# A change to a kernel

A Trainium2 kernel in raw Bass. Each change is traced through the code before it is run; then its result is given, and at the end why.

## The inputs

From the reference program:

~~~python
D_MODEL = 1024
BATCH = 1
SEQ = 256
DEPTH = 2
HEAD_DIM = 64
N_HEADS = D_MODEL // HEAD_DIM
A_HEADS = N_HEADS // 2
B_HEADS = N_HEADS - A_HEADS
B_KV_HEADS = max(1, B_HEADS // 4)
C_HEADS = N_HEADS
C_KV_HEADS = max(1, C_HEADS // 4)
MIX_WIDTH = N_HEADS * HEAD_DIM
A_PATTERNS = ((128, 1), (512, 4), (2048, 16))
A_BLOCK = 64
B_WINDOW = 128
B_BLOCK = 128
C_BLOCK = 128
GRID_W = 64
ROPE_THETA = 10000.0
ROPE_AXIS_DIM = HEAD_DIM // 2
ALIBI_MAX_BIAS = 8.0
RMS_EPS = 1e-6
MOE_GROUPS = 4
MOE_EXPERTS = 8
MOE_TOP_K = 2
MOE_D_FF = D_MODEL // 4
A_W = A_HEADS * HEAD_DIM
B_QW = B_HEADS * HEAD_DIM
B_KVW = B_KV_HEADS * HEAD_DIM
AB_SPLITS = (A_W, 2 * A_W, 3 * A_W, 3 * A_W + B_QW, 3 * A_W + B_QW + B_KVW)
AB_PROJ = 3 * A_W + B_QW + 2 * B_KVW
C_QW = C_HEADS * HEAD_DIM
C_KVW = C_KV_HEADS * HEAD_DIM
C_SPLITS = (C_QW, C_QW + C_KVW)
C_PROJ = C_QW + 2 * C_KVW
N_EVEN = (DEPTH + 1) // 2
N_ODD = DEPTH // 2
kernel_name = 'hybrid_dilated_window_axial_hmoe'
def setup_inputs(seed: int = 0) -> dict:
    key = jax.random.key(seed)
    ks = jax.random.split(key, 21)
    def nrm(k, shape, scale):
        return jax.random.normal(k, shape, jnp.float32) * scale
    def gain(k, shape):
        return 1.0 + 0.02 * jax.random.normal(k, shape, jnp.float32)
    return {
        'x': nrm(ks[0], (BATCH, SEQ, D_MODEL), 1.0),
        'mix_norm': gain(ks[1], (DEPTH, D_MODEL)),
        'ffn_norm': gain(ks[2], (DEPTH, D_MODEL)),
        'ab_w_in': nrm(ks[3], (N_EVEN, D_MODEL, AB_PROJ), D_MODEL ** -0.5),
        'a_q_norm': gain(ks[4], (N_EVEN, HEAD_DIM)),
        'a_k_norm': gain(ks[5], (N_EVEN, HEAD_DIM)),
        'b_q_norm': gain(ks[6], (N_EVEN, HEAD_DIM)),
        'b_k_norm': gain(ks[7], (N_EVEN, HEAD_DIM)),
        'b_sink': nrm(ks[8], (N_EVEN, B_HEADS), 0.5),
        'ab_w_out': nrm(ks[9], (N_EVEN, MIX_WIDTH, D_MODEL), MIX_WIDTH ** -0.5),
        'c_w_in': nrm(ks[10], (N_ODD, D_MODEL, C_PROJ), D_MODEL ** -0.5),
        'c_q_norm': gain(ks[11], (N_ODD, HEAD_DIM)),
        'c_k_norm': gain(ks[12], (N_ODD, HEAD_DIM)),
        'c_w_out': nrm(ks[13], (N_ODD, C_QW, D_MODEL), C_QW ** -0.5),
        'moe_group_w': nrm(ks[14], (DEPTH, D_MODEL, MOE_GROUPS), D_MODEL ** -0.5),
        'moe_group_b': nrm(ks[15], (DEPTH, MOE_GROUPS), 0.01),
        'moe_expert_w': nrm(ks[16], (DEPTH, MOE_GROUPS, D_MODEL, MOE_EXPERTS), D_MODEL ** -0.5),
        'moe_expert_b': nrm(ks[17], (DEPTH, MOE_GROUPS, MOE_EXPERTS), 0.01),
        'moe_w_gate': nrm(ks[18], (DEPTH, MOE_GROUPS, MOE_EXPERTS, D_MODEL, MOE_D_FF), D_MODEL ** -0.5),
        'moe_w_up': nrm(ks[19], (DEPTH, MOE_GROUPS, MOE_EXPERTS, D_MODEL, MOE_D_FF), D_MODEL ** -0.5),
        'moe_w_down': nrm(ks[20], (DEPTH, MOE_GROUPS, MOE_EXPERTS, MOE_D_FF, D_MODEL), MOE_D_FF ** -0.5),
    }
def setup_inputs(seed=0):
    import zlib
    import numpy as np
    out = dict(_drawn_inputs(seed))
    spreads = {}
    factors = {'a_q_norm': 4.461,
     'a_k_norm': 4.843,
     'b_q_norm': 4.103,
     'b_k_norm': 5.337,
     'c_q_norm': 6.049,
     'c_k_norm': 5.5,
     'moe_group_b': 4.681}
    for name, (base, spread) in spreads.items():
        noise = np.random.default_rng([zlib.crc32(name.encode()), seed]).standard_normal(out[name].shape)
        drawn = base * np.exp(spread * noise) if base else spread * noise
        out[name] = jnp.asarray(drawn.astype(out[name].dtype))
    for name, factor in factors.items():
        out[name] = (out[name] * factor).astype(out[name].dtype)
    return out
~~~

## The kernel

This version passes the check below. Parts that the changes do not touch are left out, as marked.

~~~python
from contextlib import ExitStack
import numpy as np
import concourse.bass as bass
from concourse import mybir
ALU = mybir.AluOpType
ACT = mybir.ActivationFunctionType
F32 = mybir.dt.float32
I32 = mybir.dt.int32
AX = mybir.AxisListType.X
P = 128
D = 1024
SEQ = 256
NT = SEQ // P
NC = D // P
HD = 64
HEADS = 16
A_HEADS = B_HEADS = 8
GRID_W = 64
EPS = 1e-6
GROUPS, PER_GROUP = 4, 8
EXPERTS = GROUPS * PER_GROUP
DFF = 256
NR = GROUPS + EXPERTS
SLOTS = 32
ROUNDS = SEQ // SLOTS
BATCH = 4
BATCHES = EXPERTS // BATCH
HALF = 512
FAR = 1e30
UNIT = 2048
RING = 16
STAGE = BATCH
PER_BATCH = 3 * STAGE
PER_ROUND = 3 * EXPERTS
LOOP = 4
SLABS = (9, 6)
OUTS = 4
C_IDENT = 0
C_TRI = C_IDENT + P
C_ONES = C_TRI + P
C_IOTA = C_ONES + P
C_REV4 = C_IOTA + P
C_REV32 = C_REV4 + GROUPS
C_BASE = C_REV32 + EXPERTS
C_DIST = C_BASE + EXPERTS
C_MA = C_DIST + NT * SEQ
C_MB = C_MA + NT * SEQ
C_KEEP = C_MB + NT * SEQ
C_COS = C_KEEP
C_SIN = C_COS + NT * HD
C_ALL = C_SIN + NT * HD
# ... lines 52 to 79 left out
def slope(i):
    return float(np.float32(2.0 ** (-8.0 * (i + 1) / HEADS)))
def first_unit(layer, part):
    at = 0 if layer == 0 else SLABS[0] + OUTS + PER_ROUND
    return at + {"in": 0, "out": SLABS[layer], "experts": SLABS[layer] + OUTS}[part]
def hybrid_moe_kernel(nc, x_d, mix_norm, ffn_norm, ab_w_in, a_q_norm, a_k_norm, b_q_norm, b_k_norm, b_sink,
                      ab_w_out, c_w_in, c_q_norm, c_k_norm, c_w_out, moe_group_w, moe_group_b, moe_expert_w,
                      moe_expert_b, moe_w_gate, moe_w_up, moe_w_down, cst_d, out_d):
    with ExitStack() as ctx:
        def sb(name, shape, dt=F32):
            return ctx.enter_context(nc.sbuf_tensor(name, shape, dt))
        def sem(name):
            return ctx.enter_context(nc.semaphore(name))
# ... lines 93 to 102 left out
        head_g = sb("head_g", [P, 4])
        gq_bc = sb("gq_bc", [P, HD])
        gk_bc = sb("gk_bc", [P, HD])
        rope = sb("rope", [P, 4, NT, HD])
        sink = sb("sink", [P, B_HEADS])
        neg_sink = sb("neg_sink", [P, B_HEADS])
        sumsq = sb("sumsq", [P, NT])
        mean = sb("mean", [P, NT])
        rstd = sb("rstd", [P, NT])
        head_eps = sb("head_eps", [P, NT])
        newton = sb("newton", [P, 2, NT * 4])
        head_ss = sb("head_ss", [P, NT * 4])
        head_rs = sb("head_rs", [P, NT * 4])
        negmax = sb("negmax", [P, 2, NT])
        rowsum = sb("rowsum", [P, 2, NT])
        rowinv = sb("rowinv", [P, 2, NT])
        sink_e = sb("sink_e", [P, 2, NT])
        logit = sb("logit", [P, NT, NR])
        r_g = sb("r_g", [P, 6, NT, GROUPS])
        r_s = sb("r_s", [P, 12, NT])
        rank = sb("rank", [P, 2, NT])
        first_slot = sb("first_slot", [P, 2, NT])
        slot = sb("slot", [P, 2, NT])
        inside = sb("inside", [P, 2, 2, NT])
        weight = sb("weight", [P, 2, NT])
        most_i = sb("most_i", [1, 1], I32)
        most_f = sb("most_f", [1, 1])
        banks = ctx.enter_context(nc.psum_tensor("banks", [P, 8, HALF], F32))
        HT_TILES = 20
        headsT = area[:, 0:HT_TILES * SEQ].rearrange("p (n t) -> p n t", t=SEQ)
        KEYS = 8
        VW = 640
        v0 = HT_TILES * SEQ
        values = area[:, v0:v0 + NT * VW].rearrange("p (t n) -> p t n", t=NT)
        bias = area[:, v0 + NT * VW:v0 + NT * VW + 2 * HALF].rearrange("p (b t k) -> p b t k", b=2, t=NT)
        early = work[:, 2 * HALF:4 * HALF]
        raw_gw = early[:, 0:2 * NC * GROUPS].rearrange("p (l n) -> p l n", l=2)
        raw_ew = early[:, 64:64 + 2 * NC * EXPERTS].rearrange("p (l g n) -> p l g n", l=2, g=GROUPS)
        raw_rope = early[:, 576:576 + 2 * NT * HD]
        gathered = area[:, 0:2 * NC * P].rearrange("p (b c s) -> p b c s", b=2, c=NC)
        outputs = area[:, 2048:2048 + D]
        onehot = area[:, 3072:3072 + 2 * NT * P].rearrange("p (b t s) -> p b t s", b=2, t=NT)
        weighted = area[:, 3584:3584 + NT * P].rearrange("p (t s) -> p t s", t=NT)
        weighted2 = area[:, 3840:3840 + NT * P].rearrange("p (t s) -> p t s", t=NT)
        scatter = area[:, 4096:4096 + NT * P]
        silu = area[:, 4352:4352 + DFF]
        hidden = area[:, 4608:4608 + DFF]
        hiddenT = area[:, 4864:4864 + 2 * P].rearrange("p (k s) -> p k s", k=2)
        r_e = area[:, 5120:5120 + 8 * NT * EXPERTS].rearrange("p (i t e) -> p i t e", i=8, t=NT)
        def work3(i):
            return work[:, 2 * i * HALF:2 * (i + 1) * HALF]
        spare = tokens[:, :, :, :].rearrange("p t c k -> p (t c k)")
        square = spare[:, 0:2 * HALF].rearrange("p (b n) -> p b n", b=2)
        normed = spare[:, 2 * HALF:4 * HALF].rearrange("p (b n) -> p b n", b=2)
        rot = work3(1).rearrange("p (b n) -> p b n", b=2)
        prob = work3(0).rearrange("p (b t k) -> p b t k", b=2, t=NT)
        score = work3(1).rearrange("p (b t k) -> p b t k", b=2, t=NT)
        probT = work3(2).rearrange("p (b c q) -> p b c q", b=2, c=NT)
        attT = headsT
        ident = cst[:, C_IDENT:C_IDENT + P]
        tri = cst[:, C_TRI:C_TRI + P]
        ones = cst[:, C_ONES:C_ONES + P]
        iota = cst[:, C_IOTA:C_IOTA + P]
        def bank(i):
            return banks[:, i, :]
        def bank2(i, a):
            return banks[:, i, :].rearrange("p (a b) -> p a b", a=a)
        Y_MIX = [[6, 7], [0, 1]]
        Y_MOE = [[4, 5], [6, 7]]
        s_x = sem("x_loaded")
        s_first = sem("first_constants_loaded")
        s_small = sem("small_inputs_loaded")
        s_unit = [sem(f"unit_loaded{i}") for i in range(RING)]
        s_used = sem("units_used")
        s_prep = sem("pool_prepared")
        s_pchain = sem("pool_chain")
        s_bias = sem("bias_ready")
        s_tail = sem("tail_cleared")
        s_dve = sem("dve_chain")
        s_x0 = sem("x_updated")
        s_sq = sem("act_square_sum")
        s_rstd = sem("inverse_rms_ready")
        s_tok = sem("tokens_normalised")
        s_proj = sem("mixer_output_in_psum")
        s_count_ps = sem("counts_in_psum")
        s_tokT_ps = sem("tokT_in_psum")
        s_tokT_a = sem("tokT_by_act")
        s_tokT_v = sem("tokT_by_dve")
        s_sqh = sem("head_squares")
        s_slab = sem("slab_taken")
        s_val = sem("values_taken")
        s_hT_ps = sem("headT_in_psum")
        s_hT = sem("headT_ready")
        s_sc_ps = sem("scores_in_psum")
        s_sc = sem("scores_max_ready")
        s_p = sem("prob_ready")
        s_pT_ps = sem("probT_in_psum")
        s_pT = sem("probT_ready")
        s_sink = sem("sink_term")
        s_norm = sem("prob_normalised")
        s_pv_ps = sem("attT_in_psum")
        s_att = sem("attT_ready")
        s_rl_ps = sem("router_logits")
        s_rd = sem("router_differences")
        s_re = sem("router_exponentials")
        s_pick = sem("experts_picked")
        s_pos_ps = sem("ranks_in_psum")
        s_most = sem("largest_count_ready")
        s_zero = sem("keys_cleared")
        class Signals:
            def __init__(self, name):
                self.unit = s_unit if name == "main" else [sem(f"extra_unit{i}") for i in range(RING)]
                self.used = s_used if name == "main" else sem("extra_units_used")
                self.slots = sem(name + "_slots_ready")
                self.chain = sem(name + "_batch_chain")
                self.onehot = sem(name + "_onehot_ready")
                self.weighted = sem(name + "_weighted_ready")
                self.gather_ps = sem(name + "_gathered_in_psum")
                self.gather = sem(name + "_gathered_ready")
                self.scatter_ps = sem(name + "_scatter_in_psum")
                self.scatter = sem(name + "_scatter_ready")
                self.silu = sem(name + "_silu_ready")
                self.hidden = sem(name + "_hidden_ready")
                self.hiddenT_ps = sem(name + "_hiddenT_in_psum")
                self.hiddenT = sem(name + "_hiddenT_ready")
                self.out_ps = sem(name + "_first_half_in_psum")
                self.out_a = sem(name + "_outputs_by_act")
                self.out_v = sem(name + "_outputs_by_dve")
                self.y_ps = sem(name + "_sums_in_psum")
                self.added = sem(name + "_sums_added")
                self.by_pe = [(self.gather_ps, 2), (self.scatter_ps, 1), (self.hiddenT_ps, 1), (self.out_ps, 1),
                              (self.y_ps, 2 * NT)]
                self.by_act = [(self.scatter, 1), (self.silu, 1), (self.hiddenT, 1), (self.out_a, 1)]
                self.by_dve = [(self.chain, 8), (self.onehot, 1), (self.weighted, 1), (self.gather, 2),
                               (self.hidden, 1), (self.out_v, 1), (self.added, 1)]
        main, extra = Signals("main"), Signals("extra")
        s_done = sem("output_stored")
        def loaded(n):
            return 16 * (n // RING + 1)
        class Round:
            def __init__(self, sig, layer, first_batch, unit0, turns):
                self.sig, self.layer, self.first = sig, layer, first_batch
                self.unit0, self.turns = unit0, turns
            def batches_before(self, step, place):
                return self.first + (LOOP * step + place)
            def ring_slot(self, place, stage, j):
                return (self.unit0 + PER_BATCH * place + STAGE * stage + j) % RING
            def unit_loaded(self, step, place, stage, j):
                k = self.unit0 + PER_BATCH * place + STAGE * stage + j
                return 16 * (k // RING + 1) + 16 * (LOOP * PER_BATCH // RING) * step + 16 * self.turns
            def units_used(self, step, place, stage):
                return (self.unit0 + PER_BATCH * place + STAGE * (stage + 1)) + LOOP * PER_BATCH * step \
                    + RING * self.turns
        PER_SLOTS = 6
        def residual_ready(eng, m, t):
            if m == 0:
                eng.wait_ge(s_x, 16 * NT)
            elif m % 2:
                eng.wait_ge(s_x0, NT * (m // 2) + t + 1)
            else:
                eng.wait_ge(main.added, BATCHES * m // 2 + 1)
                eng.wait_ge(extra.added, (ROUNDS - 1) * BATCHES * m // 2 + 1)
        def over_batches(eng, body):
            with eng.Fori(0, BATCHES // LOOP) as step:
                for place in range(LOOP):
                    body(step, place)
        def start_signals(eng, *signals):
            for per_batch in signals:
                for s, count in per_batch:
                    eng.sem_inc(s, count)
        def all_rounds(eng, layer, one_round, counts, after=None):
            one_round(Round(main, layer, BATCHES * layer + 1, first_unit(layer, "experts"), 0), 0)
            eng.wait_ge(s_most, layer + 1)
            most = eng.value_load(most_i[0:1, 0:1], min_val=0, max_val=SEQ)
            with eng.If(most > SLOTS):
                with eng.Fori(1, ROUNDS) as rnd:
                    before = (ROUNDS - 1) * layer - 1 + rnd
                    one_round(Round(extra, layer, before * BATCHES + 1, 0, before * (PER_ROUND // RING) + 1), rnd)
                if after:
                    after()
            with eng.Else():
                for s, count in counts:
                    eng.sem_inc(s, (ROUNDS - 1) * count)
        def per_round(per_batch):
            return [(s, BATCHES * count) for s, count in per_batch]
        def head_place(layer, h):
            if layer == 1:
                return h // 2, KEYS + 2 * (h // 4) + h % 2, HD * (h // 4)
            if h < A_HEADS:
                return h // 2, KEYS + h, HD * h
            return h // 2, KEYS + A_HEADS + 2 * ((h - 8) // 4) + h % 2, 512 + HD * ((h - 8) // 4)
        SLAB_PLAN = [
            [("heads", 0, 0, 0), ("keys", 2, KEYS, 1), ("values", 4, 0, None),
             ("heads", 1, 2, 0), ("keys", 3, KEYS + 4, 1), ("values", 5, 256, None),
             ("heads", 6, 4, 2), ("shared2", 8, KEYS + 8, 3), ("heads", 7, 6, 2)],
            [("shared4", 4, KEYS, "k"), ("values", 5, 0, None),
             ("heads", 0, 0, "q"), ("heads", 1, 2, "q"), ("heads", 2, 4, "q"), ("heads", 3, 6, "q")],
        ]
        QK_SLAB = [[1, 4, 7, 8], [2, 3, 4, 5]]
        V_SLAB = [[2, 5, 7, 7], [1, 1, 1, 1]]
        EARLY = (3, 4)
        PARTS = 4
        PARTS_AT = [[3] * 8, [1] * 8]
        OUT_AT = {9: (0, 0), 10: (0, 1), 11: (1, 0), 12: (1, 1), 15: (2, 0), 16: (2, 1)}
        def mixer_order(layer):
            parts = [(s, part) for s in range(SLABS[layer]) for part in range(PARTS)]
            order = []
            def fill(count):
                for _ in range(count):
                    s, part = parts.pop(0)
                    order.append(("slab", s, part))
                    if part == 0 and s:
                        order.append(("rotate", s - 1, 0))
                    if part == 2 and s:
                        order.append(("turn_heads", s - 1, 0))
            fill(EARLY[layer] * PARTS)
            for h in range(HEADS + 2):
                if h < HEADS:
                    order.append(("scores", h, 0))
                if h < len(PARTS_AT[layer]):
                    fill(PARTS_AT[layer][h])
                if h == len(PARTS_AT[layer]):
                    order.append(("rotate", SLABS[layer] - 1, 0))
                if h == len(PARTS_AT[layer]) + 1:
                    order.append(("turn_heads", SLABS[layer] - 1, 0))
                if h in OUT_AT:
                    order.append(("project_out",) + OUT_AT[h])
                if h >= 3 and h % 2 == 1:
                    order.append(("prob_values", (h - 3) // 2, 0))
                if 1 <= h <= HEADS:
                    order.append(("turn_prob", h - 1, 0))
            assert not parts
            return order
        TURNS = [[], []]
        for lay in range(2):
            for s, (kind, _, tile, g) in enumerate(SLAB_PLAN[lay]):
                if kind in ("heads", "keys", "shared2"):
                    TURNS[lay].append((s, tile, g, 0))
                elif kind == "shared4":
                    TURNS[lay] += [(s, tile, g, 0), (s, tile + 4, g, 1)]
        def turns_before(layer, slab):
            return (len(TURNS[0]) if layer else 0) + sum(t[0] < slab for t in TURNS[layer])
        def norm_slabs_before(layer, slab):
            n = sum(k != "values" for k, *_ in SLAB_PLAN[0]) if layer else 0
            return n + sum(k != "values" for k, *_ in SLAB_PLAN[layer][:slab])
        NORMED = [(lay, s) for lay in range(2) for s in range(SLABS[lay]) if SLAB_PLAN[lay][s][0] != "values"]
        def values_before(layer, slab):
            n = sum(k in ("values", "shared2") for k, *_ in SLAB_PLAN[0]) if layer else 0
            return n + sum(k in ("values", "shared2") for k, *_ in SLAB_PLAN[layer][:slab])
        def head_rows(layer, s, k, part):
            if SLAB_PLAN[layer][s][0] == "shared4":
                return normed[:, part, :].rearrange("p (t n) -> p t n", t=NT)
            return normed[:, k, :].rearrange("p (t n) -> p t n", t=NT)
        block = ctx.enter_context(nc.Block())
        @block.sync
        def _(sp):
            for u in extra.unit:
                sp.sem_inc(u, 16)
            for t in range(NT):
                sp.dma_start(x[:, t, :], x_d[0, t * P:(t + 1) * P, :]).then_inc(s_x, 16)
            sp.dma_start(cst[:, C_IDENT:C_IDENT + P], cst_d[:, C_IDENT:C_IDENT + P]).then_inc(s_first, 16)
            for m in range(2):
                sp.dma_start(gains[:, m:4:2, :], (mix_norm, ffn_norm)[m].rearrange("l (p c) -> p l c", c=NC))\
                    .then_inc(s_first, 16)
            def room(n):
                if n >= RING:
                    sp.wait_ge(s_used, n - RING + 1)
            def load_in(layer, s):
                w_in = (ab_w_in, c_w_in)[layer][0].rearrange("(p c) n -> p c n", c=NC)
                n, col = first_unit(layer, "in") + s, SLAB_PLAN[layer][s][1]
                room(n)
                sp.dma_start(ring[n % RING][:, :].rearrange("p (c n) -> p c n", c=NC),
                             w_in[:, :, 256 * col:256 * col + 256]).then_inc(s_unit[n % RING], 16)
            def load_small():
                sp.dma_start(cst[:, P:C_KEEP], cst_d[:, P:C_KEEP]).then_inc(s_small, 16)
                sp.dma_start(raw_rope, cst_d[:, C_KEEP:C_ALL]).then_inc(s_small, 16)
                for c, g in enumerate((a_q_norm, a_k_norm, b_q_norm, b_k_norm)):
                    for r in range(2):
                        sp.dma_start(head_g[r * HD:(r + 1) * HD, c:c + 1], g[0].rearrange("(p c) -> p c", c=1))\
                            .then_inc(s_small, 16)
                sp.dma_start(gq_bc[:, :], c_q_norm[0].partition_broadcast(P)).then_inc(s_small, 16)
                sp.dma_start(gk_bc[:, :], c_k_norm[0].partition_broadcast(P)).then_inc(s_small, 16)
                sp.dma_start(sink[:, :], b_sink[0].partition_broadcast(P)).then_inc(s_small, 16)
                sp.dma_start(raw_gw, moe_group_w.rearrange("l (p c) g -> p l (c g)", c=NC)).then_inc(s_small, 16)
                for l in range(2):
                    sp.dma_start(raw_ew[:, l, :, :], moe_expert_w[l].rearrange("g (p c) e -> p g (c e)", c=NC))\
                        .then_inc(s_small, 16)
                    sp.dma_start(router_b[:, l, 0:GROUPS], moe_group_b[l].partition_broadcast(P)).then_inc(s_small, 16)
                    sp.dma_start(router_b[:, l, GROUPS:NR],
                                 moe_expert_b[l].rearrange("g e -> (g e)").partition_broadcast(P)).then_inc(s_small, 16)
            for layer in range(2):
                for s in range(SLABS[layer]):
                    load_in(layer, s)
                    if layer == 0 and s == 1:
                        load_small()
                w_out = (ab_w_out, c_w_out)[layer][0]
                for s in range(OUTS):
                    n = first_unit(layer, "out") + s
                    room(n)
                    sp.dma_start(ring[n % RING][:, :].rearrange("p (c n) -> p c n", c=2),
                                 w_out[256 * s:256 * s + 256, :].rearrange("(c p) n -> p c n", p=P))\
                        .then_inc(s_unit[n % RING], 16)
                gate = moe_w_gate[layer].rearrange("g e (p c) f -> (g e) p (c f)", c=NC)
                up = moe_w_up[layer].rearrange("g e (p c) f -> (g e) p (c f)", c=NC)
                down = moe_w_down[layer].rearrange("g e (c p) n -> (g e) p c n", p=P)
                def load_round(rd, rnd):
                    sig = rd.sig
                    if sig is extra:
                        sp.wait_ge(s_used, first_unit(layer, "experts") + PER_ROUND)
                        sp.wait_ge(sig.used, RING * rd.turns)
                    for b in range(BATCHES):
                        for stage, w in enumerate((gate, up, down)):
                            for j in range(STAGE):
                                k = rd.unit0 + PER_BATCH * b + STAGE * stage + j
                                if k >= RING:
                                    sp.wait_ge(sig.used, RING * rd.turns + k - RING + 1)
                                e = BATCH * b + j
                                if stage < 2:
                                    src, dst = w[e], ring[k % RING][:, :]
                                else:
                                    src, dst = w[e], ring[k % RING][:, :].rearrange("p (c n) -> p c n", c=2)
                                sp.dma_start(dst, src).then_inc(sig.unit[k % RING], 16)
                def last_used():
                    sp.wait_ge(extra.used, (ROUNDS - 1) * PER_ROUND * (layer + 1) + RING)
                all_rounds(sp, layer, load_round, [(u, 16 * PER_ROUND // RING) for u in extra.unit], last_used)
            sp.wait_ge(main.added, 2 * BATCHES + 1)
            sp.wait_ge(extra.added, 2 * (ROUNDS - 1) * BATCHES + 1)
            for t in range(NT):
                sp.dma_start(out_d[0, t * P:(t + 1) * P, :], x[:, t, :]).then_inc(s_done, 16)
            sp.wait_ge(s_done, 16 * NT)
        SMALL = 2 + 8 + 3 + 1 + 2 * 3
        @block.gpsimd
        def _(pool):
            n = [0]
            def link(ins):
                n[0] += 1
                ins.then_inc(s_pchain, 1)
                pool.wait_ge(s_pchain, n[0])
            pool.wait_ge(s_first, 48)
            pool.wait_ge(s_small, 16 * SMALL)
            for c in (0, 2):
                link(nc.gpsimd.tensor_scalar(head_g[:, c:c + 1], head_g[:, c:c + 1], -1.0, None, ALU.mult))
            for c in (1, 3):
                link(nc.gpsimd.tensor_scalar(head_g[:, c:c + 1], head_g[:, c:c + 1], 8.0, None, ALU.mult))
            nc.gpsimd.tensor_scalar(neg_sink[:, :], sink[:, :], -1.0, None, ALU.mult).then_inc(s_prep, 1)
            def table(h):
                if h >= 2:
                    pool.wait_ge(s_sc, 2 * (h - 1))
                mask = (C_MA, C_MB)[h // A_HEADS]
                i = 2 * h if h < A_HEADS else 2 * (h - A_HEADS) + 1
                b = bias[:, h % 2, :, :].rearrange("p t k -> p (t k)")
                link(nc.gpsimd.tensor_scalar(b, cst[:, C_DIST:C_DIST + HALF], slope(i), None, ALU.mult))
                nc.gpsimd.tensor_tensor(b, b, cst[:, mask:mask + HALF], ALU.add).then_inc(s_bias, 1)
            keys = area[:, KEYS * SEQ:HT_TILES * SEQ]
            nc.gpsimd.memset(keys, 0.0).then_inc(s_zero, 1)
            for layer in range(2):
                nc.gpsimd.tensor_copy(router_w[:, layer, :, 0:GROUPS],
                                      raw_gw[:, layer, :].rearrange("p (c g) -> p c g", c=NC)).then_inc(s_prep, 1)
                for g in range(GROUPS):
                    a = GROUPS + g * PER_GROUP
                    nc.gpsimd.tensor_copy(router_w[:, layer, :, a:a + PER_GROUP],
                                          raw_ew[:, layer, g, :].rearrange("p (c e) -> p c e", c=NC))\
                        .then_inc(s_prep, 1)
            for i, (g, scale) in enumerate(((gq_bc, -1.0), (gk_bc, 8.0))):
                link(nc.gpsimd.tensor_scalar(g[:, :], g[:, :], scale, None, ALU.mult))
                for t in range(NT):
                    nc.gpsimd.tensor_tensor(rope[:, 2 * i, t, :], raw_rope[:, HD * t:HD * t + HD],
                                            g[:, :], ALU.mult).then_inc(s_prep, 1)
                    for b in range(2):
                        sin_v = raw_rope[:, HD * (NT + t):HD * (NT + t + 1)].rearrange("p (a b j) -> p a b j", a=2, b=2)
                        nc.gpsimd.tensor_tensor(
                            rope[:, 2 * i + 1, t, :].rearrange("p (a b j) -> p a b j", a=2, b=2)[:, :, b, :],
                            sin_v[:, :, b, :],
                            g[:, :].rearrange("p (a b j) -> p a b j", a=2, b=2)[:, :, 1 - b, :],
                            ALU.mult).then_inc(s_prep, 1)
            for h in range(HEADS):
                table(h)
            pool.wait_ge(s_tokT_ps, 4 * 2 + 1)
            nc.gpsimd.memset(keys, 0.0).then_inc(s_zero, 1)
        PREP = 1 + 2 * (1 + GROUPS) + 2 * NT * 3
        @block.tensor
        def _(pe):
            def transpose_tokens(m, t):
                residual_ready(pe, m, t)
                if m == 0:
                    pe.wait_ge(s_first, 48)
                rows = x[:, t, :].rearrange("q (p c) -> q c p", c=NC)
                for c in range(NC):
                    ins = pe.transpose(bank(2 + 2 * t + c // 4)[:, c % 4 * P:(c % 4 + 1) * P], rows[:, c, :], ident)
                    if c % 4 == 3:
                        ins.then_inc(s_tokT_ps, 1)
            def tokT_ready(m, t):
                pe.wait_ge(s_tokT_a, NT * m + t + 1)
                pe.wait_ge(s_tokT_v, NT * m + t + 1)
            def slab(layer, s, part):
                n = first_unit(layer, "in") + s
                if s >= 2 and part == 0:
                    pe.wait_ge(s_slab, norm_slabs_before(layer, s - 1))
                    pe.wait_ge(s_val, values_before(layer, s - 1))
                pe.wait_ge(s_unit[n % RING], loaded(n))
                w = ring[n % RING][:, :].rearrange("p (c n) -> p c n", c=NC)
                t = part // 2
                if s == 0 and part % 2 == 0:
                    tokT_ready(2 * layer, t)
# ... lines 507 to 540 left out
            def turn_prob(layer, h):
                g = HEADS * layer + h
                pe.wait_ge(s_norm, g + 1)
                if h >= 2:
                    pe.wait_ge(s_pT, g - 1)
                for c in range(NT):
                    for t in range(NT):
                        ins = pe.transpose(bank2(2 + h % 2, NT)[:, c, t * P:(t + 1) * P],
                                           prob[:, h % 2, t, c * P:(c + 1) * P], ident)
                ins.then_inc(s_pT_ps, 1)
            def prob_values(layer, i):
                pe.wait_ge(s_pT, HEADS * layer + 2 * i + 2)
                pe.wait_ge(s_val, values_before(layer, V_SLAB[layer][i // 2] + 1))
                if i:
                    pe.wait_ge(s_att, HEADS // 2 * layer + i)
                for c in range(NT):
                    for r in range(2):
                        vcol = head_place(layer, 2 * i + r)[2]
                        ins = pe.matmul(bank(4)[r * HD:(r + 1) * HD, 0:SEQ], values[:, c, vcol:vcol + HD],
                                        probT[:, r, c, :], start=(c == 0), stop=(c == NT - 1))
                ins.then_inc(s_pv_ps, 1)
# ... lines 562 to 578 left out
            def router_logits(layer, t):
                tokT_ready(2 * layer + 1, t)
                if layer == 0:
                    pe.wait_ge(s_prep, PREP)
                for c in range(NC):
                    ins = pe.matmul(bank(6)[:, t * NR:(t + 1) * NR], tokT[:, c, t * P:(t + 1) * P],
                                    router_w[:, layer, c, :], start=(c == 0), stop=(c == NC - 1))
                ins.then_inc(s_rl_ps, 1)
            def ranks(layer):
                pe.wait_ge(s_pick, layer + 1)
                picked = r_e[:, 7, :, :]
                for t in range(NT):
                    o = bank(0)[:, t * EXPERTS:(t + 1) * EXPERTS]
                    for b in range(t):
                        pe.matmul(o, ones, picked[:, b, :], start=(b == 0), stop=False)
                    ins = pe.matmul(o, tri, picked[:, t, :], start=(t == 0), stop=True)
                ins.then_inc(s_pos_ps, 1)
                for t in range(NT):
                    ins = pe.matmul(bank(1)[:, 0:EXPERTS], ones, picked[:, t, :], start=(t == 0), stop=(t == NT - 1))
                ins.then_inc(s_count_ps, 1)
# ... lines 599 to 606 left out
                    def arrived(stage):
                        for j in range(STAGE):
                            pe.wait_ge(sig.unit[rd.ring_slot(place, stage, j)], rd.unit_loaded(step, place, stage, j))
# ... lines 610 to 693 left out
            def square_sum(m, t):
                residual_ready(act, m, t)
                nc.scalar.activation(work3(2 * t), x[:, t, :], ACT.Square,
                                     accum_out=sumsq[:, t:t + 1]).then_inc(s_sq, 1)
            def take_tokT(m, t):
                if m == 0:
                    act.wait_ge(s_first, 48)
                act.wait_ge(s_tokT_ps, 4 * m + 2 * t + 1)
                for c in range(NC // 2):
                    ins = nc.scalar.activation(tokT[:, c, t * P:(t + 1) * P], bank2(2 + 2 * t, 4)[:, c, :], ACT.Copy,
                                               scale=gains[:, m, c:c + 1])
                ins.then_inc(s_tokT_a, 1)
            def before_mixer_or_moe(m):
                square_sum(m, 0)
                take_tokT(m, 0)
                take_tokT(m, 1)
                square_sum(m, 1)
# ... lines 711 to 763 left out
            def take_probT(layer, h):
                g = HEADS * layer + h
                act.wait_ge(s_pT_ps, g + 1)
                act.wait_ge(s_pv_ps, HEADS // 2 * layer + h // 2)
                nc.scalar.activation(probT[:, h % 2, :, :], bank2(2 + h % 2, NT), ACT.Copy).then_inc(s_pT, 1)
            def take_att(layer, i):
                act.wait_ge(s_pv_ps, HEADS // 2 * layer + i + 1)
                nc.scalar.activation(attT[:, i, :], bank(4)[:, 0:SEQ], ACT.Copy).then_inc(s_att, 1)
            def router(layer):
                act.wait_ge(s_rd, 2 * layer + 1)
                nc.scalar.activation(r_g[:, 5, :, :], r_g[:, 4, :, :], ACT.Exp).then_inc(s_re, 1)
                act.wait_ge(s_rd, 2 * layer + 2)
                nc.scalar.activation(r_s[:, 6, :], r_s[:, 5, :], ACT.Exp).then_inc(s_re, 1)
            def experts(rd, rnd):
                sig = rd.sig
                def batch(step, place):
                    g = rd.batches_before(step, place)
                    act.wait_ge(sig.scatter_ps, g + 1)
                    nc.scalar.activation(scatter, bank(7)[:, 0:SEQ], ACT.Copy).then_inc(sig.scatter, 1)
                    act.wait_ge(sig.used, rd.units_used(step, place, 0))
                    act.wait_ge(sig.hidden, g)
                    nc.scalar.activation(silu, bank(0)[:, 0:DFF], ACT.Silu).then_inc(sig.silu, 1)
                    act.wait_ge(sig.hiddenT_ps, g + 1)
                    nc.scalar.activation(hiddenT, bank2(6, 4)[:, 0:2, :], ACT.Copy).then_inc(sig.hiddenT, 1)
                    act.wait_ge(sig.out_ps, g + 1)
                    nc.scalar.activation(outputs[:, 0:HALF], bank(2), ACT.Copy).then_inc(sig.out_a, 1)
# ... lines 790 to 808 left out
        def _(dve):
            n = [0]
            V = nc.vector
            def link(ins):
                n[0] += 1
                ins.then_inc(s_dve, 1)
                dve.wait_ge(s_dve, n[0])
            def inverse_root(y, v, k):
                half, cube = newton[:, 0, 0:k], newton[:, 1, 0:k]
                link(V.tensor_scalar(half.bitcast(I32), v.bitcast(I32), 1, None, ALU.logical_shift_right))
                link(V.tensor_scalar(y.bitcast(I32), half.bitcast(I32), -1.0, float(0x5f3759df), ALU.mult, ALU.add))
                for _ in range(3):
                    link(V.tensor_tensor(half, y, y, ALU.mult))
                    link(V.scalar_tensor_tensor(cube, half, -0.5, v, ALU.mult, ALU.mult))
                    link(V.scalar_tensor_tensor(y, cube, 1.5, y, ALU.add, ALU.mult))
            def inverse_rms(m):
                dve.wait_ge(s_sq, NT * (m + 1))
                link(V.tensor_scalar(mean[:, :], sumsq[:, :], 1.0 / D, EPS, ALU.mult, ALU.add))
                inverse_root(rstd[:, :], mean[:, :], NT)
                if m % 2 == 0:
                    link(V.tensor_scalar(head_eps[:, :], mean[:, :], HD * EPS, None, ALU.mult))
                dve.sem_inc(s_rstd, 1)
            def normalise_tokens():
                for t in range(NT):
                    V.tensor_scalar(tokens[:, t, :, :], x[:, t, :].rearrange("q (p c) -> q c p", c=NC),
                                    rstd[:, t:t + 1], None, ALU.mult).then_inc(s_tok, 1)
            def take_tokT(m, t):
                if m == 0:
                    dve.wait_ge(s_first, 48)
                dve.wait_ge(s_tokT_ps, 4 * m + 2 * t + 2)
                V.tensor_tensor(tokT[:, NC // 2:NC, t * P:(t + 1) * P], bank2(3 + 2 * t, 4),
                                gains[:, m, NC // 2:NC].unsqueeze(2).to_broadcast([P, NC // 2, P]),
                                ALU.mult).then_inc(s_tokT_v, 1)
# ... lines 842 to 886 left out
                    def quarter(v, b):
                        return v.rearrange("p (h a b j) -> p h a b j", a=2, b=2, j=16)[:, :, :, b, :]
# ... lines 889 to 929 left out
            def normalise_prob(layer, h):
                g, b = HEADS * layer + h, h % 2
                dve.wait_ge(s_p, g + 1)
                if layer == 0 and h >= A_HEADS:
                    link(V.tensor_tensor(rowsum[:, b, :], rowsum[:, b, :], sink_e[:, b, :], ALU.add))
                link(V.reciprocal(rowinv[:, b, :], rowsum[:, b, :]))
                for t in range(NT):
                    ins = V.tensor_scalar(prob[:, b, t, :], prob[:, b, t, :], rowinv[:, b, t:t + 1], None, ALU.mult)
                ins.then_inc(s_norm, 1)
            def residual(layer, t):
                for half in range(2):
                    if t == 0:
                        dve.wait_ge(s_proj, 2 * layer + 1)
                    elif half == 0:
                        dve.wait_ge(s_proj, 2 * layer + 2)
                    else:
                        dve.wait_ge(s_used, first_unit(layer, "experts"))
                    xs = x[:, t, half * HALF:(half + 1) * HALF]
                    ins = V.tensor_tensor(xs, bank(Y_MIX[t][half]), xs, ALU.add)
                ins.then_inc(s_x0, 1)
            def router(layer):
                G = [r_g[:, i, :, :] for i in range(6)]
                E = [r_e[:, i, :, :] for i in range(8)]
                S = [r_s[:, i, :] for i in range(12)]
                rev4 = cst[:, C_REV4:C_REV4 + GROUPS].unsqueeze(1).to_broadcast([P, NT, GROUPS])
                rev32 = cst[:, C_REV32:C_REV32 + EXPERTS].unsqueeze(1).to_broadcast([P, NT, EXPERTS])
                def over(s, k):
                    return s.unsqueeze(2).to_broadcast([P, NT, k])
# ... lines 958 to 973 left out
                def best(src, top, onehot):
                    link(V.tensor_reduce(top, src, AX, ALU.max))
                    link(V.tensor_tensor(E[1], src, over(top, EXPERTS), ALU.is_equal))
                    link(V.tensor_tensor(E[2], E[1], rev32, ALU.mult))
                    link(V.tensor_reduce(S[2], E[2], AX, ALU.max))
                    link(V.tensor_tensor(onehot, E[2], over(S[2], EXPERTS), ALU.is_equal))
# ... lines 980 to 1005 left out
                def flat(v):
                    return v.rearrange("p i t -> p (i t)")
                links = [0]
                def then(ins):
                    links[0] += 1
                    ins.then_inc(sig.slots, 1)
                    dve.wait_ge(sig.slots, PER_SLOTS * rounds + links[0])
# ... lines 1013 to 1094 left out
_INS = ['x', 'mix_norm', 'ffn_norm', 'ab_w_in', 'a_q_norm', 'a_k_norm', 'b_q_norm', 'b_k_norm', 'b_sink',
        'ab_w_out', 'c_w_in', 'c_q_norm', 'c_k_norm', 'c_w_out', 'moe_group_w', 'moe_group_b', 'moe_expert_w',
        'moe_expert_b', 'moe_w_gate', 'moe_w_up', 'moe_w_down']
def kernel(**inputs):
# ... lines 1099 to 1102 left out
    for name in _INS + ["shape_constants"]:
        a = shape_constants() if name == "shape_constants" else np.ascontiguousarray(inputs[name])
        arrays[f"in_{name}"] = a
        args.append(nc.dram_tensor(f"in_{name}", a.shape, F32, kind="ExternalInput").ap())
    out = nc.dram_tensor("out_x", (1, SEQ, D), F32, kind="ExternalOutput").ap()
# ... lines 1108 to 1111 left out
~~~

## The check

Each version is built for the chip and then run in the instruction-level simulator with its race detector on. The run must end, and the outputs must be finite and agree with the reference within bounds. A version can fail by a data race, a semaphore race, a deadlock, NaN or inf, wrong values, a read of memory that it has not written, or a refusal by the build. The simulator fills memory that was never written with NaN and refuses most reads of bytes that still belong to an earlier tile.

## Change 1, to the kernel above

~~~diff
--- before.py
+++ after.py
@@ -300,10 +300,10 @@
         ]
         QK_SLAB = [[1, 4, 7, 8], [2, 3, 4, 5]]
         V_SLAB = [[2, 5, 7, 7], [1, 1, 1, 1]]
-        EARLY = (3, 4)
+        EARLY = (3, 3)
         PARTS = 4
-        PARTS_AT = [[3] * 8, [1] * 8]
-        OUT_AT = {9: (0, 0), 10: (0, 1), 11: (1, 0), 12: (1, 1), 15: (2, 0), 16: (2, 1)}
+        PARTS_AT = [[3] * 8, [1] * 12]
+        OUT_AT = {14: (0, 0), 15: (0, 1), 16: (1, 0), 17: (1, 1)}
         def mixer_order(layer):
             parts = [(s, part) for s in range(SLABS[layer]) for part in range(PARTS)]
             order = []
~~~

### Trace

1. The hunk alters three constants.
 - `EARLY` for layer 1 goes from 4 to 3, so fewer slabs precede the first `scores`.
 - `PARTS_AT[1]` goes from eight ones to twelve, which also moves the last `rotate` and `turn_heads` to h = 12 and 13.
 - `OUT_AT` moves pieces 0 and 1 to h = 14..17 and drops `(2, 0)` and `(2, 1)`, for both layers.
 - Touched through the order: `headsT`, the projection banks, s_hT, s_slab, s_used and s_proj. No shape, bank or tile is new.

2. Does `assert not parts` still hold? Layer 0 has 9*4 = 36 parts: 12 early plus 8*3 = 24, unchanged. Layer 1 has 6*4 = 24: 12 early plus 12*1. Both lists are emptied exactly, and `parts.pop(0)` never meets an empty list.

3. Layer 0, heads against turns. `scores` for group h//4 uses `QK_SLAB[0] = [1, 4, 7, 8]`. `turn_heads` of slab s-1 is appended at part 2 of slab s. Before scores 0, slabs 0..2 are filled, so slab 1 is turned. Before scores 4, 24 parts are out, so slab 4 is turned during slab 5. Before scores 8, all 36 are out, so slab 7 is turned during slab 8. Slab 8 is turned at h = 9, ahead of scores 12. This layer's attention order is intact.

4. Layer 1, first trip. `SLAB_PLAN[1]` puts shared keys in slab 0, values in slab 1, and `("heads", 0, 0, "q")` in slab 2. `head_place(1, 0)` gives query tile 0, which slab 2 supplies. `QK_SLAB[1][0] = 2` says the same. `fill(12)` emits slabs 0, 1 and 2. Inside it, `turn_heads` 0 comes at slab 1 part 2 and `turn_heads` 1 at slab 2 part 2. Then `order.append(("scores", h, 0))` follows with h = 0. Where is `turn_heads` 2? It needs slab 3 part 2, and one part is emitted per h: slab 3 part 0 at h = 0, part 1 at h = 1, part 2 at h = 2. So it comes after scores 0, 1 and 2.

5. Before the change, `fill(16)` included slab 3 part 2, so `turn_heads` 2 preceded scores 0. Now scores 0 on the tensor queue wants query tile 0, whose transposition sits later in that queue. `turn_heads` produces s_hT_ps and a taker then gives s_hT, which by its name "headT_ready" guards the read of `headsT`. The bodies of `scores` and `turn_heads` are left out, so the exact wait value is not visible. The printed counterpart in `prob_values` waits `values_before(layer, V_SLAB[layer][i // 2] + 1)`, and the helper `turns_before(layer, slab)` exists for the same form with `QK_SLAB`.

6. Can the tensor engine pass the wait by reordering? The Trainium skill's TensorE page says that only LDWEIGHTS is pulled ahead, while MATMULs keep program order. A wait at scores 0 therefore holds back slab 3 and `turn_heads` 2, which are the only source of the awaited increments. The cycle is closed.

7. Later trips of layer 1. Before scores 4, 16 parts are out: slab 3 is turned only at slab 4 part 2, at h = 6. Before scores 8, 20 are out: slab 4 turns at slab 5 part 2, at h = 10. Slab 5 turns at h = 13, after scores 12. Each group is late in the same way, so the first one is no accident of a boundary.

8. `OUT_AT` timing: piece 0 uses `attT` tiles 0 and 1, made by `prob_values` 1 at h = 5. Piece 1 uses tiles 2 and 3, made by `prob_values` 3 at h = 9. Issue at h = 14..17 comes later than both, and `range(HEADS + 2)` reaches 17.

9. Who issues piece 2 now? The code following the mixer loop and `project_out` are left out. If the tail handles only piece 3, piece 2 is lost. If it takes whatever `OUT_AT` omits, nothing is lost. The printed lines do not settle it.

10. Weighing: step 4 is fixed by the emitted order on every schedule. Its expected form is a permanent wait of scores 0 in layer 1. Were the unseen wait weaker, the result would be a race or stale queries instead, which is less likely. The forecast is a deadlock.

Verdict before the run: it deadlocks (chance of passing: 3 in 100).

### Result

The version deadlocked.

~~~text
DeadlockException: Deadlock detected!
simulate(): machine quiescent with 21 timeline(s) still parked — deadlock:
  Core 0: DVE waits for PE, PE waits for ACT, ACT waits for DVE.
  The program has branches, so an instruction said to be still to come may never run.
  Core 0: DVE is stuck at I-6880 (EventSemaphore, just before kernel.py:912): scores_in_psum (Sem139) is 16 and must be >= 17. PE I-3222 (Matmult, kernel.py:538) would add 1, but comes 1 instruction after I-3221, where PE is stuck; 15 more instructions would add to it.
  Core 0: PE is stuck at I-3221 (Matmult, kernel.py:538): headT_ready (Sem138) is 9 and must be >= 10. ACT I-5238 (Activat
~~~

## Why change 1 failed

Another version passed the same check. Against the failing version:

~~~diff
--- before.py
+++ after.py
@@ -300,10 +300,10 @@
         ]
         QK_SLAB = [[1, 4, 7, 8], [2, 3, 4, 5]]
         V_SLAB = [[2, 5, 7, 7], [1, 1, 1, 1]]
-        EARLY = (3, 3)
+        EARLY = (3, 4)
         PARTS = 4
-        PARTS_AT = [[3] * 8, [1] * 12]
-        OUT_AT = {14: (0, 0), 15: (0, 1), 16: (1, 0), 17: (1, 1)}
+        PARTS_AT = [[3] * 8, [2,1,1,0, 1,1,1,1]]
+        OUT_AT = {9: (0, 0), 10: (0, 1), 11: (1, 0), 12: (1, 1), 15: (2, 0), 16: (2, 1)}
         def mixer_order(layer):
             parts = [(s, part) for s in range(SLABS[layer]) for part in range(PARTS)]
             order = []
~~~

The emitted order in layer 1 puts a wait ahead of its only source. `EARLY = (3, 3)` makes `fill(12)` emit slabs 0 to 2. `if part == 2 and s:` appends `turn_heads` of slab s - 1, so only slabs 0 and 1 have their `turn_heads` entry before scores 0, and slab 1, which holds values, adds no turn to `TURNS`. Head 0 needs query tile 0, from slab 2 (`QK_SLAB[1][0]`).

`TURNS` counts 7 turns in layer 0, plus 2 for the `shared4` slab: 9. Slab 2's turn is the tenth. The message agrees: `headT_ready` is 9 and must be >= 10. That turn follows slab 3 part 2, emitted at h = 2, behind scores 0 on the same tensor queue. DVE lacks the 17th `scores_in_psum`, 16 having come from layer 0, and ACT waits for DVE. The message text names this cycle.

`EARLY = (3, 4)` is the cure: 16 early parts include slab 3 part 2. `PARTS_AT[1]`, now `[2,1,1,0, 1,1,1,1]`, spends the other 8 and turns slab 3 at h = 1, slab 4 at h = 6 and slab 5 at h = 9, before scores 4, 8 and 12. The restored `OUT_AT` does not bear on the message.

The deciding rule comes from the code and the message. A chip (not run) would hang: the Trainium skill's page on hangs lists an unsatisfiable set of semaphore waits as a cause.

The trace in hindsight. The forecast was right. Steps 4 and 5 decided it: slab 2's turn comes after scores 0, which waits for it. The counts in steps 2, 3 and 7 recompute.

Step 5 rested on the left-out bodies of `scores` and `turn_heads` and inferred the wait's form from `turns_before`; the message confirms it with 9 against 10, which also settles the weaker-wait alternative in step 10.

Step 9 stayed open on the dropped `(2, 0)` and `(2, 1)`. For layer 0 the result shows only this much: the tensor engine reached layer 1's scores, and `residual` needs `s_used` to reach `first_unit(layer, "experts")`, so no unit increment was lost there. Layer 1's tail was never reached, and the passing version lists both entries again.

To carry over. When a change moves work between lists that build one engine's instruction order, write out the order and check that the producer of each semaphore count stands ahead of the first wait for it, for every group and every layer.
